# A change to a kernel

A Trainium2 kernel in raw Bass. Each change is traced through the code before it is run; then its result is given, and at the end why.

## The inputs

From the reference program:

~~~python
D_MODEL = 1024
BATCH = 1
SEQ = 512
DEPTH = 2
DEC_BATCH = 8
DEC_SEQ = 1
PAST_LEN = 256
PAGE_SIZE = 128
HEAD_DIM = 64
D_PLE = 256
A_HEADS = 8
A_BRANCHES = ((128, 1), (512, 4), (2048, 16))
A_WIN_MAX = max(w for w, _ in A_BRANCHES)
B_HEADS = 4
B_DK = 64
B_DV = 128
B_GATE_RANK = 16
B_GATE_TAU = 16.0
B_CHUNK = 64
C_HEADS = 16
C_KV_HEADS = 4
C_IDX_HEADS = 8
C_IDX_DIM = 64
C_TOPK_MAX = 256
D_FF = ((8 * D_MODEL + 3 * 256 - 1) // (3 * 256)) * 256
N_BUCKETS = 32
REL_MAX_DIST = A_WIN_MAX
BIAS_HEADS = max(A_HEADS, C_HEADS)
Q_BLOCK = 128
NORM_EPS = 1e-6
N_AB = (DEPTH + 1) // 2
N_C = DEPTH // 2
AB_SPLITS = (A_HEADS * HEAD_DIM, A_HEADS * HEAD_DIM, A_HEADS * HEAD_DIM,
             B_HEADS * B_DK, B_HEADS * B_DK, B_HEADS * B_DV, B_GATE_RANK, B_HEADS * B_DV)
C_SPLITS = (C_HEADS * HEAD_DIM, C_KV_HEADS * HEAD_DIM, C_KV_HEADS * HEAD_DIM,
            C_IDX_HEADS * C_IDX_DIM, C_IDX_DIM, C_IDX_HEADS)
~~~

The reference program's inputs, by name, type and shape:

~~~text
x_prompt: float32 [1, 512, 1024]
x_sample: float32 [8, 1, 1024]
cache_a_k: float32 [1, 8, 256, 8, 64]
cache_a_v: float32 [1, 8, 256, 8, 64]
state_b: float32 [1, 8, 4, 64, 128]
cache_c_k: float32 [1, 20, 128, 4, 64]
cache_c_v: float32 [1, 20, 128, 4, 64]
cache_c_ik: float32 [1, 20, 128, 64]
page_table: int32 [8, 2]
p_prompt: float32 [2, 1, 512, 256]
p_sample: float32 [2, 8, 1, 256]
rel_bias: float32 [32, 16]
g_mix: float32 [2, 1024]
w_in_ab: float32 [1, 1024, 3088]
a_q_norm: float32 [1, 64]
a_k_norm: float32 [1, 64]
b_gate_w2: float32 [1, 16, 256]
b_gate_b: float32 [1, 256]
b_out_norm: float32 [1, 128]
w_out_ab: float32 [1, 1024, 1024]
w_in_c: float32 [1, 1024, 2120]
c_q_norm: float32 [1, 64]
c_k_norm: float32 [1, 64]
c_ik_norm: float32 [1, 64]
w_out_c: float32 [1, 1024, 1024]
g_ffn: float32 [2, 1024]
w_ff1: float32 [2, 1024, 2816]
w_ff3: float32 [2, 1024, 2816]
w_ff2: float32 [2, 2816, 1024]
g_ple: float32 [2, 1024]
w_ple_gate: float32 [2, 1024, 1024]
w_ple_proj: float32 [2, 256, 1024]
~~~

## The kernel

This version passes the check below. Parts that the changes do not touch are left out, as marked.

~~~python
import math
from contextlib import ExitStack
import numpy as np
import concourse.bass as bass
from concourse import mybir
from concourse.alu_op_type import AluOpType as ALU
F32 = mybir.dt.float32
F32R = mybir.dt.float32r
I32 = mybir.dt.int32
ACT = mybir.ActivationFunctionType
AX = mybir.AxisListType
P = 128
DM, KC = 1024, 8
SEQ, NS = 512, 8
NT = SEQ + NS
HALF = NT // 2
DFF, FC = 2816, 22
DPLE = 256
HD = 64
# ... lines 20 to 26 left out
GC = 64
NCH = SEQ // GC
TOPK_P, TOPK_S = 128, 64
RW = 640
# ... lines 31 to 45 stand in the diff
W_UP0 = W_OUT0 + KC
W_DN0 = W_UP0 + 2 * FC
W_PR0 = W_DN0 + 3 * KC
W_G0 = W_PR0 + 2
W_C = W_G0 + KC
W_OUT1 = W_C + C_BLOCKS
W_UP1 = W_OUT1 + KC
W_DN1 = W_UP1 + 2 * FC
W_PR1 = W_DN1 + 3 * KC
W_G1 = W_PR1 + 2
Y_BQ, Y_BK, Y_BV, Y_V, Y_BG, Y_Q, Y_K = 0, 2, 4, 8, 12, 16, 20
# ... lines 57 to 66 left out
def build(nc, a):
    ctx = ExitStack()
    def sb(name, shape, dt=F32, scope=None):
        return (scope or ctx).enter_context(nc.sbuf_tensor(name, shape, dt))
    sems = {}
    def S(name):
        if name not in sems:
            sems[name] = ctx.enter_context(nc.semaphore(name))
        return sems[name]
    with ctx:
        x = sb("x", [P, KC, NT])
        act_hi = sb("act_hi", [P, KC, NT], F32R)
        act_lo = sb("act_lo", [P, KC, NT], F32R)
        w_raw = sb("w_raw", [P, 2, DM])
        w_hi = sb("w_hi", [P, 2, DM], F32R)
        w_lo = sb("w_lo", [P, 2, DM], F32R)
# ... lines 83 to 91 left out
        colsel = sb("colsel", [NS, P])
        sqsum = sb("sqsum", [P, NT])
# ... lines 94 to 99 stand in the diff
        nrs = sb("nrs", [P, NT])
        pt = (tmp[:, 0, 0:SEQ], tmp[:, 1, 0:SEQ], rs[:, 0, 0:SEQ], rs[:, 1, 0:SEQ])
# ... lines 102 to 213 left out
        owC = sb("owC", [P, 8, NS], scope=sC)
        sc8 = sb("sc8", [NS, NK], scope=sC)
# ... lines 216 to 221 stand in the diff
        v_sum = sb("v_sum", [P, 7, DM // 2], scope=sV)
        sV.close()
# ... lines 224 to 226 left out
        xn = sb("xn", [P, KC, NT], scope=sN)
# ... lines 228 to 230 left out
        p_raw = sb("p_raw", [P, 2, NT], scope=sP)
        p_hi = sb("p_hi", [P, 2, NT], F32R, scope=sP)
        p_lo = sb("p_lo", [P, 2, NT], F32R, scope=sP)
        t1_sum = sb("t1_sum", [P, 4, HALF], scope=sP)
# ... lines 235 to 243 stand in the diff
            return t[:, 4 * k:4 * k + 4, HALF * half:HALF * half + HALF]
        B11 = (act_quarter(act_hi, 0, 0), act_quarter(act_lo, 0, 0))
        T1 = (act_quarter(act_hi, 0, 1), act_quarter(act_lo, 0, 1))
        B21 = (act_quarter(act_hi, 1, 0), act_quarter(act_lo, 1, 0))
        B22 = (act_quarter(act_hi, 1, 1), act_quarter(act_lo, 1, 1))
# ... lines 249 to 294 stand in the diff
                UP_POOL += [("low", V_A12, f + 1)]
                UP_DVE += [("sum", V_S4, f + 1), ("low", V_S2, f + 1)]
            UP_ACT += [("e", f, 0), ("e", f, 1), ("e", f, 2)]
            UP_DVE += [("a", f)]
# ... lines 299 to 303 left out
        def count_of(order, l, *key):
            return len(order) * l + order.index(key) + 1
        def done(name, l, f):
            return count_of(UP_ORDER, l, name, f)
        def v_low_wait(eng, l, k, f):
            if k in MAIN:
                eng.wait_ge(S("up_pool"), count_of(UP_POOL, l, "low", k, f))
# ... lines 311 to 319 left out
        PS = ctx.enter_context(nc.psum_tensor("PS", [P, 8, 512], F32))
        def sample_out_a(r):
            return PS[HD * r:HD * r + HD, 6, 256:320].rearrange("p (t r b) -> p t r b", t=4, r=2)[:, :, r]
        def halves(t):
            return t.rearrange("p (h n) -> p h n", h=2)
        def slot(s):
            return PS[:, 2 * s:2 * s + 2, 0:HALF]
# ... lines 327 to 340 left out
        zeros_of = fresh.unsqueeze(1).to_broadcast([P, 2, SEQ])
        def three(t, third):
# ... lines 343 to 354 stand in the diff
            dict(b0=B_C, y=yC, n=C_BLOCKS, shift=0, normed=((4, 5, 8), (6, 8, 9), (10, 18, 11)),
                 order=tuple((n,) for n in range(C_BLOCKS)), y_rs=17),
# ... lines 357 to 378 left out
        def head_bias(queue, p, par, dst, h):
            src = bass.AP(tensor=a["rows"].tensor, offset=2 * h * RW + P - 1,
# ... lines 381 to 386 left out
        def _(sp):
# ... lines 388 to 404 left out
            def weights(b0, b1, place=0):
                def one(b, s):
                    sp.wait_ge(S("w_lo"), b - 1)
                    sp.dma_start(w_raw[:, s, :], a["w"][b + place if place else b]).then_inc(S(f"w_raw{s}"), 16)
                n = (b1 - b0) // 2
                if n:
                    with sp.Fori(0, n) as j:
                        for u in range(2):
                            one(j * 2 + (b0 + u), (b0 + u) % 2)
# ... lines 414 to 424 stand in the diff
                        v_low_wait(sp, who, V_A12, g)
                    else:
                        v_low_wait(sp, who, V_A22, g)
                sp.dma_start(v_raw[:, N % 3, :], a["w"][LAYERS[l]["w_up"] + n]).then_inc(S(f"v_raw{N % 3}"), 16)
            def down_weights(l, d):
                L = LAYERS[l]
                b, g = L["down"] + d, min(d // 4, 5)
                c0, n = GROUPS[g]
                many = 2 if g < 5 else 4
                m0 = many * (d - 4 * g)
                b0 = L["w_down"] + 3 * m0 + c0 // 8
                cols = slice(c0 % 8 * P, (c0 % 8 + n) * P)
                src = a["w"][b0:b0 + 3 * (many - 1) + 1:3, :, cols].rearrange("m p c -> p m c")
                sp.wait_ge(S("w_lo"), b - 1)
                sp.dma_start(w_raw[:, b % 2, :].rearrange("p (m c) -> p m c", m=many),
# ... lines 440 to 460 stand in the diff
                for d in range(FC - 2, DN):
                    down_weights(l, d)
                weights(L["gate"], L["gate"] + KC, L["w_gate"] - L["gate"])
                weights(L["gate"] + KC, end, end_place)
# ... lines 465 to 557 left out
        def _(pool):
# ... lines 559 to 564 left out
            def low(b, s):
                pool.wait_ge(S("w_hi"), b + 1)
                in_halves(w_lo[:, s, :], w_raw[:, s, :], w_hi[:, s, :].bitcast(F32),
                          ALU.subtract).then_inc(S("w_lo"), 1)
            def blocks(b0, n):
                with pool.Fori(0, n - 1, 2) as j:
                    for u in range(2):
                        low(j + (b0 + u + 2), (b0 + u) % 2)
# ... lines 573 to 614 left out
                finish(last, last)
            def last_low(l):
# ... lines 617 to 624 stand in the diff
                                   ALU.subtract).then_inc(S("up_pool"), 1)
            def ffn(l):
                L = LAYERS[l]
# ... lines 628 to 641 stand in the diff
                pool.wait_ge(S("w_lo"), L["down"] + DN)
                if l == 0:
                    blocks(L["down"] + DN - 2, KC)
                    low(B_C, B_C % 2)
                    pool.wait_ge(S("w_lo"), B_C + 2)
# ... lines 647 to 651 left out
            other = (slice(HD, P), slice(0, HD))
            own = (slice(0, HD), slice(HD, P))
            highs = [0]
            def split_high(t, *places):
                for hi in places:
                    pool.tensor_copy(hi, t).then_inc(S("A_hi"), 1)
# ... lines 658 to 664 left out
            def split_q(pair, par):
                hi, twin, lo, t = place_a(pair, par)
# ... lines 667 to 738 left out
        def _(pe):
# ... lines 740 to 776 left out
            def act_chunk(k):
                def wait(c):
                    pe.wait_ge(S("n_lo"), NORMED[k] + c + 1)
                return wait
# ... lines 781 to 870 left out
            def ffn(l):
                L = LAYERS[l]
                f0 = FREE_V * l + 1
                def out_block(j, u, **by):
                    pe.wait_ge(S("free_v"), j + (f0 + u))
                    block_products(j + (L["out"] + u), (L["out"] + u) % 2, u, by.get("chunks", EVERY), act_hi, act_lo,
                                   arrived=by.get("arrived"), step=by.get("step"))
# ... lines 878 to 894 left out
                for o in range(KC):
                    b = L["proj"] + o // 4
                    if o >= 2:
                        pe.wait_ge(S("up_act"), count_of(UP_ACT, l, "pp", o - 2))
                    block_products(b if o % 4 == 0 else None, b % 2, o % 2,
                                   [(o % 4 * 2 + c, c) for c in range(2)], p_hi, p_lo,
                                   inc="w_used" if o % 4 == 3 else "part")
                    if o == 2:
                        norm_sum(3 * l + 1)
# ... lines 904 to 910 stand in the diff
                    elif name == "P3":
# ... lines 912 to 927 stand in the diff
                                           start=fresh_bank and j == 0 and i == 0, stop=j == 3 and i == 2,
                                           skip_group_check=True)
                    mm.then_inc(S("u_p"), 1)
                def down(g, m):
# ... lines 932 to 934 left out
                    pe.wait_ge(S("w_lo"), b + 1)
                    pe.wait_ge(S("up_dve"), count_of(UP_DVE, l, "h_low", c0 + n - 1))
                    pe.wait_ge(S("free_v"), f0 + 8 + KC * g + m)
                    for half in range(2):
                        cols = slice(HALF * half, HALF * half + HALF)
                        for c in range(n):
                            j = m % (2 if g < 5 else 4) * n + c
                            place = (c0 + c) % KC
                            for i, (w, r) in enumerate(((w_hi, h_hi), (w_hi, h_lo), (w_lo, h_hi))):
                                mm = pe.matmul(PS[:, 4 + 2 * at + half, 0:HALF], w[:, b % 2, j * P:(j + 1) * P],
# ... lines 945 to 964 stand in the diff
                    down(4, m)
                for m in range(KC):
                    down(5, m)
# ... lines 968 to 979 left out
            def by_chunk(b, s, place, order, signals=0, arrived=None):
                pe.wait_ge(S("w_lo"), b + 1)
                for k, c in enumerate(order):
                    if arrived is not None:
                        arrived(c)
                    for half in range(2):
                        cols = slice(HALF * half, HALF * half + HALF)
# ... lines 987 to 1335 left out
        def _(act):
# ... lines 1337 to 1347 left out
            def high(b, s, slot_used=True):
                act.wait_ge(S(f"w_raw{s}"), b * 8 + (16 - 8 * s))
                if slot_used:
                    act.wait_ge(S("w_used"), b - 1)
                act.activation(w_hi[:, s, :], w_raw[:, s, :], ACT.Copy).then_inc(S("w_hi"), 1)
# ... lines 1353 to 1444 left out
            def ffn(l):
                L = LAYERS[l]
                v0 = FREE_V * l + 2
                for m in range(KC):
                    high(L["out"] + m + 2, (L["out"] + m) % 2)
                    if m == 0:
                        act.dma_start(p_raw[:], a["pT"][l]).then_inc(S("p_in"), 16)
                    if m == 3:
                        act.wait_ge(S("p_in"), 16 * (l + 1))
                        act.activation(p_hi[:], p_raw[:], ACT.Copy).then_inc(S("p_hi"), 1)
# ... lines 1455 to 1459 left out
                def project(o):
                    if o % 4 == 3:
                        act.wait_ge(S("w_used"), L["proj"] + o // 4 + 1)
# ... lines 1463 to 1484 stand in the diff
                        src = v_raw[:, N % 3, at:at + DM // 2]
                    else:
                        act.wait_ge(S("up_dve"), count_of(UP_DVE, l, "sum", k, f))
# ... lines 1488 to 1502 stand in the diff
                    act.activation(sqsum[:, HALF * (f % 2):HALF * (f % 2) + HALF], PS[:, BZ, 0:HALF],
# ... lines 1504 to 1550 stand in the diff
                        up_high(f + 1, V_S1)
                    gate_first(f)
# ... lines 1553 to 1560 stand in the diff
                high(L["down"] + DN - 3, (L["down"] + DN - 3) % 2)
                h_high(FC - 1)
                for b in range(L["down"] + DN - 2, L["down"] + DN):
# ... lines 1564 to 1869 left out
        def _(dve):
# ... lines 1871 to 1884 left out
            def low(k, c):
                g = (V_MIX, V_FFN, V_PLE)[k % 3] + KC * (k // 3) + c
                dve.wait_ge(S("n_hi"), NORMED[k] + c + 1)
                dve.scalar_tensor_tensor(act_lo[:, c, :], x[:, c, :], vecs[:, g:g + 1], act_hi[:, c, :].bitcast(F32),
                                         ALU.mult, ALU.subtract).then_inc(S("n_lo"), 1)
# ... lines 1890 to 1893 left out
            def attention(pairs, base, xs, ps, stat, bias, between=None):
# ... lines 1895 to 1904 left out
                def scale(i):
# ... lines 1906 to 1925 left out
            def ffn(l):
                L = LAYERS[l]
                clear_sum()
                for m in range(KC):
                    dve.wait_ge(S("w_used"), L["out"] + m + 1)
                    dve.tensor_tensor(halves(x[:, m, :]), slot(m % 2), halves(x[:, m, :]),
                                      ALU.add).then_inc(S("free_v"), 1)
                    if m < KC - 1:
# ... lines 1934 to 1942 stand in the diff
                    a11, a12 = v_raw[:, first_raw % 3, 0:half], v_raw[:, first_raw % 3, half:DM]
                    a21, a22 = v_raw[:, second_raw % 3, 0:half], v_raw[:, second_raw % 3, half:DM]
# ... lines 1945 to 1948 left out
                    elif k == V_S2:
                        dve.wait_ge(S("up_dve"), count_of(UP_DVE, l, "sum", V_S1, f))
                        t, u, op = v_sum[:, V_S1, :], a11, ALU.subtract
                    elif k == V_S4:
                        dve.wait_ge(S("up_dve"), count_of(UP_DVE, l, "sum", V_S2, f))
# ... lines 1954 to 1956 left out
                    dve.tensor_tensor(v_sum[:, k, :], t, u, op).then_inc(S("up_dve"), 1)
                def up_low(f, k):
                    if k == V_S1:
                        dve.wait_ge(S("up_dve"), count_of(UP_DVE, l, "sum", V_S2, f))
                    elif k == V_S2:
                        dve.wait_ge(S("up_dve"), count_of(UP_DVE, l, "sum", V_S4, f))
                    dve.wait_ge(S("up_act"), count_of(UP_ACT, l, "high", k, f))
                    dve.tensor_tensor(v_lo[:, k, :], v_sum[:, k, :], v_hi[:, k, :].bitcast(F32),
                                      ALU.subtract).then_inc(S("up_dve"), 1)
                def normalized(c):
                    g = V_FFN + KC * l + c
                    ins = dve.scalar_tensor_tensor(xn[:, c, :], x[:, c, :], vecs[:, g:g + 1], nrs[:], ALU.mult, ALU.mult)
                    ins.then_inc(S("up_dve"), 1)
                def moving_sum(i, c):
                    b11, b12 = xn[:, c:c + 2, first], xn[:, c:c + 2, second]
                    b21, b22 = xn[:, 4 + c:6 + c, first], xn[:, 4 + c:6 + c, second]
                    t = [s[:, c:c + 2, :] for s in t_sum]
                    if i == 1:
# ... lines 1975 to 1981 stand in the diff
                    else:
# ... lines 1983 to 1998 stand in the diff
                def combine(after, f, out, t, bank):
                    dve.wait_ge(S("u_p"), done(after, l, f))
                    dve.tensor_tensor(out, t, PS[:, bank, 0:HALF], ALU.add).then_inc(S("up_dve"), 1)
                def c22(f):
                    dve.wait_ge(S("up_dve"), count_of(UP_DVE, l, "p15", f))
                    combine("P7", f, sq[:, 1, second], p15, BX)
# ... lines 2005 to 2011 stand in the diff
                    combine("P5", f, p15, p1_of(f), BY)
                def snapshot_2(f):
# ... lines 2014 to 2024 stand in the diff
                    dve.tensor_tensor(h_lo[:, f % KC, :], tmp[:, 0, :], h_hi[:, f % KC, :].bitcast(F32),
                                      ALU.subtract).then_inc(S("up_dve"), 1)
                def down(g, m):
                    n = KC * g + m
                    if last_of_block(g, m):
                        dve.wait_ge(S("w_used"), down_block(l, g, m) + 1)
                    else:
                        dve.wait_ge(S("part"), d_place(l, g, m))
                    if g:
                        dve.wait_ge(S("free_v"), d0 + n - KC + 1)
                    dve.tensor_tensor(halves(x[:, m, :]), slot(2 + n % 2), halves(x[:, m, :]),
                                      ALU.add).then_inc(S("free_v"), 1)
                def block_low(b):
                    dve.wait_ge(S("w_hi"), b + 1)
                    s, n = b % 2, DM // 2
# ... lines 2040 to 2087 stand in the diff
                        up_low(f, V_S3)
                        if f - 1 >= DG:
# ... lines 2090 to 2111 stand in the diff
                        up_sum(f + 1, V_S3)
                c22(FC - 1)
                down(4, 2)
# ... lines 2115 to 2499 left out
def kernel(**inputs):
# ... lines 2501 to 2504 left out
    def blocks(w):
        k, m = w.shape
        pad = np.zeros((k, -m % P), f32)
        w = np.concatenate([w, pad], axis=1)
        return w.reshape(k // P, P, -1, P).transpose(2, 1, 0, 3).reshape(-1, P, k)
# ... lines 2510 to 2521 left out
        up = np.stack([blocks(i["w_ff1"][l]), blocks(i["w_ff3"][l])], axis=1)
        down = np.concatenate([i["w_ff2"][l], np.zeros((3 * DM - DFF, DM), f32)], axis=0)
# ... lines 2524 to 2531 left out
    by_chunk = [i[n][l].reshape(KC, P).T for n in ("g_mix", "g_ffn", "g_ple") for l in range(2)]
# ... lines 2533 to 2536 left out
        np.ones((P, 1), f32)], axis=1)
# ... lines 2538 to 2572 left out
    tensors["rows"] = nc.dram_tensor("scratch_rows", (24, 2, RW), F32, kind="Internal").ap()
# ... lines 2574 to 2588 left out
~~~

## The check

Each version is built for the chip and then run in the instruction-level simulator with its race detector on. The run must end, and the outputs must be finite and agree with the reference within bounds. A version can fail by a data race, a semaphore race, a deadlock, NaN or inf, wrong values, a read of memory that it has not written, or a refusal by the build. The simulator fills memory that was never written with NaN and refuses most reads of bytes that still belong to an earlier tile.

## Change 1, to the kernel above

~~~diff
--- before.py
+++ after.py
@@ -31,15 +31,19 @@
 AB_BLOCKS = 25
 C_BLOCKS = 18
 DG, DN = 4, 22
+FS = 4
+UP = 2 * FS
 B_AB = 0
 B_OUT0 = B_AB + AB_BLOCKS
 B_PR0 = B_OUT0 + KC
-B_D0 = B_PR0 + 2
+B_UP0 = B_PR0 + 2
+B_D0 = B_UP0 + UP
 B_G0 = B_D0 + DN
 B_C = B_G0 + KC
 B_OUT1 = B_C + C_BLOCKS
 B_PR1 = B_OUT1 + KC
-B_D1 = B_PR1 + 2
+B_UP1 = B_PR1 + 2
+B_D1 = B_UP1 + UP
 B_G1 = B_D1 + DN
 N_BLOCKS = B_G1 + KC
 W_OUT0 = AB_BLOCKS
@@ -94,6 +98,9 @@
         sq = sb("sq", [P, 2, NT])
         sR = ExitStack()
         t4_lo = sb("t4_lo", [P, 4, HALF], F32R, scope=sR)
+        sR.close()
+        sR = ExitStack()
+        t4_sum = sb("t4_sum", [P, 4, HALF], scope=sR)
         sR.close()
         rs = sb("rs", [P, 2, NT])
         tmp = sb("tmp", [P, 2, NT])
@@ -216,6 +223,9 @@
         wk8 = sb("wk8", [NS, NK], scope=sC)
         sC.close()
         t_hi = sb("t_hi", [P, 3, 4, HALF], F32R)
+        sT = ExitStack()
+        t23_sum = sb("t23_sum", [P, 2, 4, HALF], scope=sT)
+        sT.close()
         t_lo = sb("t_lo", [P, 2, 4, HALF], F32R)
         v_hi = sb("v_hi", [P, 7, DM // 2], F32R)
         sV = ExitStack()
@@ -235,9 +245,7 @@
         sP.close()
         h_lo = sb("h_lo", [P, KC, NT], F32R)
         pp = sb("pp", [P, KC, NT])
-        def quarters(t):
-            return t.rearrange("p i n -> p (i n)").rearrange("p (c n) -> p c n", c=4)
-        t_sum = (t1_sum[:], quarters(tmp[:]), quarters(sq[:]), quarters(p_raw[:]))
+        t_sum = (t1_sum[:], t23_sum[:, 0], t23_sum[:, 1], t4_sum[:])
         first, second = slice(0, HALF), slice(HALF, NT)
         V_A11, V_A12, V_A22, V_S1, V_S2, V_S4, V_S3 = range(7)
         def act_quarter(t, k, half):
@@ -249,46 +257,54 @@
         T2 = (t_hi[:, 0], t_lo[:, 0])
         T3 = (t_hi[:, 1], t_lo[:, 1])
         T4 = (t_hi[:, 2], t4_lo[:])
-        MOVING = ("B11", "T1", "B21", "T2", "B22", "T3", "T4")
-        moving = dict(zip(MOVING, (B11, T1, B21, T2, B22, T3, T4)))
+        moving = dict(B11=B11, T1=T1, B21=B21, T2=T2, B22=B22, T3=T3, T4=T4)
+        LATER = ("T2", "T3", "T4", "T1")
         def moving_place(name, c):
-            return 2 * MOVING.index(name) + c // 2 + 1
+            return KC + 2 * LATER.index(name) + c // 2 + 1
         PRODUCT = dict(P1=(V_A11, "B11", 2, True), P2=(V_A12, "B21", 2, False), P3=(V_S4, "B22", 1, False),
                        P4=(V_A22, "T4", 0, False), P5=(V_S1, "T1", 1, True), P6=(V_S2, "T2", 0, True),
                        P7=(V_S3, "T3", 0, False))
         BX, BY, BZ = 0, 1, 2
-        UP_ORDER = []
-        for f in range(FC):
-            UP_ORDER += [("P1", f)] + ([("P4", f - 1)] if f else []) + [(n, f) for n in ("P5", "P2", "P6", "P3", "P7")]
-        UP_ORDER.append(("P4", FC - 1))
         MAIN = (V_A11, V_A12, V_A22)
         SUMS = (V_S1, V_S2, V_S4, V_S3)
-        UP_POOL = [("low", k, 0) for k in MAIN]
-        UP_ACT = [("high", k, 0) for k in MAIN + SUMS]
-        UP_ACT += [("pp", o) for o in range(KC)]
-        UP_ACT += [("p1", 0)]
-        UP_DVE = [("sum", k, 0) for k in SUMS] + [("low", k, 0) for k in SUMS]
-        UP_DVE += [("xn", c) for c in range(4)] + [("t", 1, 0), ("t", 1, 2)] + [("xn", c) for c in range(4, KC)]
-        UP_DVE += [("t", 2, 0), ("t", 2, 2), ("p15", 0), ("t", 3, 0), ("t", 3, 2), ("u2", 0), ("t", 4, 0), ("t", 4, 2)]
-        UP_DVE += [("c12", 0)]
-        for f in range(FC):
+        UP_ORDER = [("B12", 0)]
+        for f in range(FS, FC):
+            UP_ORDER += [("P1", f)] + ([("P4", f - 1)] if f > FS else []) + [(n, f) for n in ("P5", "P2", "P6", "P3", "P7")]
+        UP_ORDER.append(("P4", FC - 1))
+        UP_POOL = [("low", k, FS) for k in MAIN]
+        UP_ACT = [("pp", o) for o in range(KC)]
+        UP_DVE = [("xn", c) for c in range(KC)] + [("t", 1, 0), ("t", 1, 2), ("t", 2, 0), ("t", 2, 2)]
+        for f in range(FS):
+            UP_ACT += [("e", f, i) for i in range(3)]
+            UP_DVE += [("low", k, FS) for k in SUMS] if f == FS - 1 else []
+            UP_DVE += [("a", f)]
+            if f == 0:
+                UP_DVE += [("t", 3, 0), ("t", 3, 2), ("t", 4, 0), ("t", 4, 2)]
+            if f == FS - 2:
+                UP_ACT += [("high", k, FS) for k in MAIN + SUMS]
+                UP_DVE += [("sum", k, FS) for k in SUMS]
+            UP_ACT += [("h_high", f)]
+            UP_DVE += [("h", f), ("h_low", f)]
+        for f in range(FS, FC):
             more = f + 1 < FC
-            if f:
-                UP_ACT += [("high", V_S3, f), ("p1", f)]
-                UP_DVE += [("c22", f - 1), ("low", V_S3, f), ("c21", f - 1), ("h", f - 1), ("p15", f)]
+            if f > FS:
+                UP_ACT += [("high", V_S3, f)]
+                UP_DVE += [("c22", f - 1), ("low", V_S3, f), ("c21", f - 1), ("h", f - 1)]
+            UP_ACT += [("p1", f)]
+            UP_DVE += [("p15", f)]
             if more:
                 UP_ACT += [("high", V_A11, f + 1)]
                 UP_POOL += [("low", V_A11, f + 1)]
                 UP_DVE += [("sum", V_S1, f + 1)]
-            if f:
+            if f > FS:
                 UP_ACT += [("high", V_A22, f), ("h_high", f - 1)]
                 UP_POOL += [("low", V_A22, f)]
-                UP_DVE += [("h_low", f - 1), ("u2", f)]
+                UP_DVE += [("h_low", f - 1)]
+            UP_DVE += [("u2", f)]
             if more:
                 UP_ACT += [("high", V_S1, f + 1)]
                 UP_DVE += [("sum", V_S2, f + 1), ("low", V_S1, f + 1)]
-            if f:
-                UP_DVE += [("c12", f)]
+            UP_DVE += [("c12", f)]
             UP_ACT += [("g0", f)]
             if more:
                 UP_ACT += [("high", V_A12, f + 1), ("high", V_S2, f + 1)]
@@ -343,12 +359,12 @@
             return (t[:, 0, :], t[:, 1, :], sq[:, third, 0:SEQ])
         xsA, psA3, xsC, psC3 = three(xA, 0), three(pA, 1), three(xC, 1), three(pC, 0)
         LAYERS = (
-            dict(out=B_OUT0, down=B_D0, proj=B_PR0, gate=B_G0, w_up=W_UP0, w_down=W_DN0, w_proj=W_PR0, w_gate=W_G0),
-            dict(out=B_OUT1, down=B_D1, proj=B_PR1, gate=B_G1, w_up=W_UP1, w_down=W_DN1, w_proj=W_PR1, w_gate=W_G1),
+            dict(out=B_OUT0, up=B_UP0, down=B_D0, proj=B_PR0, gate=B_G0, w_up=W_UP0, w_down=W_DN0, w_proj=W_PR0, w_gate=W_G0),
+            dict(out=B_OUT1, up=B_UP1, down=B_D1, proj=B_PR1, gate=B_G1, w_up=W_UP1, w_down=W_DN1, w_proj=W_PR1, w_gate=W_G1),
         )
         D_ALL = KC * len(GROUPS)
         FREE_V = 8 + D_ALL + 8
-        NORMED = (0, 8, 22, 30, 38, 52)
+        NORMED = (0, 8, 24, 32, 40, 56)
         IN = (
             dict(b0=B_AB, y=yA, n=AB_BLOCKS, shift=-1, normed=((17, 25, 0),),
                  order=((0,), (1,), (2,), (3, 9), *((n,) for n in range(9, AB_BLOCKS))), y_rs=0),
@@ -414,11 +430,10 @@
                 if 2 * n < b1 - b0:
                     one(b1 - 1, (b1 - 1) % 2)
             def up_block(l, n):
-                N, f = 2 * FC * l + n, n // 2
+                N = 2 * (FC - FS) * l + n - UP
                 if N >= 3:
                     old = N - 3
-                    F = old // 2
-                    who, g = F // FC, F % FC
+                    who, g = old // (2 * (FC - FS)), FS + old // 2 % (FC - FS)
                     sp.wait_ge(S("up_dve"), count_of(UP_DVE, who, "sum", V_S3, g))
                     if old % 2 == 0:
                         v_low_wait(sp, who, V_A11, g)
@@ -440,21 +455,21 @@
                              src).then_inc(S(f"w_raw{b % 2}"), 16)
             def layer_weights(l, end, end_place):
                 L = LAYERS[l]
-                weights(L["out"] + 2, L["out"] + 4, 46 * l)
+                weights(L["out"] + 2, L["proj"], (W_OUT1 - B_OUT1) * l)
+                weights(L["proj"], L["up"], L["w_proj"] - L["proj"])
+                weights(L["up"], L["up"] + 4, L["w_up"] - L["up"])
                 for name, n in ((("kv_out", 32), ("s_out", 16)) if l == 0 else (("kv_out", 80),)):
                     sp.wait_ge(S(name), n)
-                sp.wait_ge(S("w_used"), L["out"] + 1)
-                for n in range(3):
+                for n in range(UP, UP + 3):
                     up_block(l, n)
-                weights(L["out"] + 4, L["proj"], 46 * l)
-                weights(L["proj"], L["down"], L["w_proj"] - L["proj"])
-                up_block(l, 3)
-                for d in range(2):
-                    down_weights(l, d)
-                for f in range(FC):
+                weights(L["up"] + 4, L["down"], L["w_up"] - L["up"])
+                down_weights(l, 0)
+                up_block(l, UP + 3)
+                down_weights(l, 1)
+                for f in range(FS, FC):
                     if f + 2 < FC:
                         up_block(l, 2 * f + 4)
-                    if 4 <= f and f - 2 < DN:
+                    if f - 2 < DN:
                         down_weights(l, f - 2)
                     if f + 2 < FC:
                         up_block(l, 2 * f + 5)
@@ -617,8 +632,7 @@
                 b = IN[l]["b0"] + IN[l]["n"] + 1
                 low(b, b % 2)
             def up_low(l, f, k):
-                n = 2 * f + (k == V_A22)
-                place = (2 * FC * l + n) % 3
+                place = (2 * (FC - FS) * l + 2 * (f - FS) + (k == V_A22)) % 3
                 at = DM // 2 * (k != V_A11)
                 pool.wait_ge(S("up_act"), count_of(UP_ACT, l, "high", k, f))
                 pool.tensor_tensor(v_lo[:, k, :], v_raw[:, place, at:at + DM // 2], v_hi[:, k, :].bitcast(F32),
@@ -628,14 +642,15 @@
                 blocks(L["out"], KC // 2)
                 pool.wait_ge(S("p_hi"), l + 1)
                 in_halves(p_lo[:], p_raw[:], p_hi[:].bitcast(F32), ALU.subtract).then_inc(S("p_lo"), 1)
-                blocks(L["out"] + KC // 2, 2)
+                blocks(L["out"] + KC // 2, KC // 2 + UP - 2)
+                low(L["down"] - 2, (L["down"] - 2) % 2)
                 for k in MAIN:
-                    up_low(l, 0, k)
-                blocks(L["out"] + KC // 2 + 2, 2)
-                for f in range(FC):
+                    up_low(l, FS, k)
+                low(L["down"] - 1, (L["down"] - 1) % 2)
+                for f in range(FS, FC):
                     if f + 1 < FC:
                         up_low(l, f + 1, V_A11)
-                    if f:
+                    if f > FS:
                         up_low(l, f, V_A22)
                     if f + 1 < FC:
                         up_low(l, f + 1, V_A12)
@@ -904,7 +919,7 @@
                 pe.wait_ge(S("up_act"), count_of(UP_ACT, l, "pp", KC - 1))
                 def product(name, f):
                     k, other, bank, fresh_bank = PRODUCT[name]
-                    if name == "P1" and f:
+                    if name == "P1" and f > FS:
                         pe.wait_ge(S("up_act"), count_of(UP_ACT, l, "g0", f - 1))
                     elif name == "P2":
                         pe.wait_ge(S("up_act"), count_of(UP_ACT, l, "p1", f))
@@ -912,16 +927,16 @@
                         pe.wait_ge(S("up_dve"), count_of(UP_DVE, l, "p15", f))
                     elif name == "P4":
                         pe.wait_ge(S("up_dve"), count_of(UP_DVE, l, "c22", f))
-                    elif name == "P5" and f:
+                    elif name == "P5" and f > FS:
                         pe.wait_ge(S("up_dve"), count_of(UP_DVE, l, "c12", f - 1))
-                    elif name == "P6" and f:
+                    elif name == "P6" and f > FS:
                         pe.wait_ge(S("up_dve"), count_of(UP_DVE, l, "c21", f - 1))
                     elif name == "P7":
                         pe.wait_ge(S("up_dve"), count_of(UP_DVE, l, "u2", f))
                     v_low_wait(pe, l, k, f)
                     r_hi, r_lo = moving[other]
                     for j in range(4):
-                        if f == 0 and j % 2 == 0:
+                        if f == FS and other in LATER and j % 2 == 0:
                             pe.wait_ge(S("n_lo"), NORMED[3 * l + 1] + moving_place(other, j))
                         for i, (w, r) in enumerate(((v_hi, r_hi), (v_hi, r_lo), (v_lo, r_hi))):
                             mm = pe.matmul(PS[:, bank, 0:HALF], w[:, k, j * P:(j + 1) * P], r[:, j, :],
@@ -945,20 +960,42 @@
                                                r[:, place, cols], start=c == 0 and i == 0,
                                                stop=c == n - 1 and i == 2)
                     mm.then_inc(S("w_used" if last_of_block(g, m) else "part"), 1)
-                for f in range(FC):
+                def gate_and_value(f):
+                    for u in range(2):
+                        b = L["up"] + 2 * f + u
+                        if f:
+                            pe.wait_ge(S("up_dve"), count_of(UP_DVE, l, "ah"[u], f - 1))
+                        if f == 0 and u == 0:
+                            by_chunk(b, b % 2, 2, range(KC), arrived=act_chunk(3 * l + 1))
+                        elif f < FS - 1:
+                            block_products(b, b % 2, 2 + u, EVERY, act_hi, act_lo)
+                        else:
+                            second_half_first(b, 2 + u)
+                def second_half_first(b, place):
+                    pe.wait_ge(S("w_lo"), b + 1)
+                    for half in (1, 0):
+                        cols = slice(HALF * half, HALF * half + HALF)
+                        for c in range(KC):
+                            for i, (w, r) in enumerate(((w_hi, act_hi), (w_hi, act_lo), (w_lo, act_hi))):
+                                mm = pe.matmul(PS[:, 2 * place + half, 0:HALF], w[:, b % 2, c * P:(c + 1) * P],
+                                               r[:, c, cols], start=c == 0 and i == 0, stop=c == KC - 1 and i == 2)
+                            if place == 3 and half == 1 and c == 3:
+                                mm.then_inc(S("u_p"), 1)
+                    mm.then_inc(S("w_used"), 1)
+                for f in range(FS):
+                    gate_and_value(f)
+                for f in range(FS, FC):
                     g, m = f // DG - 1, 2 * (f % DG)
                     product("P1", f)
-                    if f:
+                    if f > FS:
                         product("P4", f - 1)
                     product("P5", f)
                     product("P2", f)
                     product("P6", f)
                     product("P3", f)
-                    if g >= 0:
-                        down(g, m)
+                    down(g, m)
                     product("P7", f)
-                    if g >= 0:
-                        down(g, m + 1)
+                    down(g, m + 1)
                 down(4, 4)
                 product("P4", FC - 1)
                 for m in range(5, KC):
@@ -1463,22 +1500,22 @@
                     else:
                         act.wait_ge(S("part"), 32 * l + o - o // 4 + 1)
                     act.activation(halves(pp[:, o, :]), slot(o % 2), ACT.Copy).then_inc(S("up_act"), 1)
+                def normal_high(c):
+                    act.wait_ge(S("up_dve"), count_of(UP_DVE, l, "xn", c))
+                    act.activation(act_hi[:, c, :], xn[:, c, :], ACT.Copy).then_inc(S("n_hi"), 1)
                 def moving_high(name, c):
-                    if name in ("B11", "B21", "B22"):
-                        k, half = int(name[1]) - 1, int(name[2]) - 1
-                        act.wait_ge(S("up_dve"), count_of(UP_DVE, l, "xn", 4 * k + c + 1))
-                        src = xn[:, 4 * k + c:4 * k + c + 2, HALF * half:HALF * half + HALF]
-                    else:
-                        i = int(name[1])
-                        act.wait_ge(S("up_dve"), count_of(UP_DVE, l, "t", i, c))
-                        src = t_sum[i - 1][:, c:c + 2, :]
-                    act.activation(moving[name][0][:, c:c + 2, :], src, ACT.Copy).then_inc(S("n_hi"), 1)
+                    i = int(name[1])
+                    act.wait_ge(S("up_dve"), count_of(UP_DVE, l, "t", i, c))
+                    if i == 1:
+                        act.wait_ge(S("u_p"), done("B12", l, 0))
+                    act.activation(moving[name][0][:, c:c + 2, :], t_sum[i - 1][:, c:c + 2, :],
+                                   ACT.Copy).then_inc(S("n_hi"), 1)
                 def up_high(f, k):
-                    F = FC * l + f
+                    F = (FC - FS) * l + f - FS
                     name = {V_A11: "P1", V_A12: "P2", V_A22: "P4", V_S1: "P5", V_S2: "P6", V_S4: "P3", V_S3: "P7"}[k]
-                    if f:
+                    if f > FS:
                         act.wait_ge(S("u_p"), done(name, l, f - 1))
-                    if k in (V_A11, V_A12, V_A22):
+                    if k in MAIN:
                         N = 2 * F + (k == V_A22)
                         act.wait_ge(S(f"v_raw{N % 3}"), 16 * (N // 3 + 1))
                         at = DM // 2 * (k != V_A11)
@@ -1488,15 +1525,20 @@
                         src = v_sum[:, k, :]
                     act.activation(v_hi[:, k, :], src, ACT.Copy).then_inc(S("up_act"), 1)
                 def gated(f):
-                    act.wait_ge(S("up_dve"), count_of(UP_DVE, l, "c12", f))
-                    act.wait_ge(S("up_act"), count_of(UP_ACT, l, "g0", f))
+                    if f < FS:
+                        act.wait_ge(S("w_used"), L["up"] + 2 * f + 1)
+                        a, e = slot(2), halves(sq[:, 0, :])
+                    else:
+                        act.wait_ge(S("up_dve"), count_of(UP_DVE, l, "c12", f))
+                        act.wait_ge(S("up_act"), count_of(UP_ACT, l, "g0", f))
+                        a, e = tmp[:, 1, :], sq[:, 0, :]
                     if f:
                         act.wait_ge(S("up_dve"), count_of(UP_DVE, l, "h", f - 1))
-                    e = count_of(UP_ACT, l, "e", f, 0)
-                    act.activation(sq[:, 0, :], tmp[:, 1, :], ACT.Exp, scale=-1.0).then_inc(S("up_act"), 1)
-                    act.wait_ge(S("up_act"), e)
+                    n = count_of(UP_ACT, l, "e", f, 0)
+                    act.activation(e, a, ACT.Exp, scale=-1.0).then_inc(S("up_act"), 1)
+                    act.wait_ge(S("up_act"), n)
                     act.activation(sq[:, 0, :], sq[:, 0, :], ACT.Ln, bias=vecs[:, V_ONE:V_ONE + 1]).then_inc(S("up_act"), 1)
-                    act.wait_ge(S("up_act"), e + 1)
+                    act.wait_ge(S("up_act"), n + 1)
                     act.activation(sq[:, 0, :], sq[:, 0, :], ACT.Exp, scale=-1.0).then_inc(S("up_act"), 1)
                 def first_products(f):
                     act.wait_ge(S("u_p"), done("P1", l, f))
@@ -1504,47 +1546,51 @@
                                    ACT.Copy).then_inc(S("up_act"), 1)
                 def gate_first(f):
                     act.wait_ge(S("u_p"), done("P2", l, f))
-                    if f:
-                        act.wait_ge(S("up_dve"), count_of(UP_DVE, l, "a", f - 1))
+                    act.wait_ge(S("up_dve"), count_of(UP_DVE, l, "a", f - 1))
                     act.activation(tmp[:, 1, first], PS[:, BZ, 0:HALF], ACT.Copy).then_inc(S("up_act"), 1)
                 def h_high(f):
                     act.wait_ge(S("up_dve"), count_of(UP_DVE, l, "h", f))
                     if f >= KC:
                         act.wait_ge(S("w_used"), L["down"] + 4 * (f // DG - 1))
                     act.activation(h_hi[:, f % KC, :], tmp[:, 0, :], ACT.Copy).then_inc(S("up_act"), 1)
-                act.wait_ge(S("w_used"), L["out"] + 1)
-                for k in MAIN + SUMS:
-                    up_high(0, k)
                 act.wait_ge(S("free_v"), v0 + KC)
                 square(3 * l + 1, KC - 1)
                 for o in range(3):
                     project(o)
                 norm(3 * l + 1)
                 project(3)
+                high(L["up"], L["up"] % 2)
                 act.wait_ge(S("w_used"), L["proj"])
-                moving_high("B11", 0)
-                project(4)
-                moving_high("B11", 2)
-                project(5)
-                moving_high("T1", 0)
-                moving_high("T1", 2)
-                project(6)
-                moving_high("B21", 0)
-                moving_high("B21", 2)
-                project(7)
-                moving_high("T2", 0)
-                moving_high("T2", 2)
-                first_products(0)
-                for name in ("B22", "T3", "T4"):
-                    moving_high(name, 0)
-                    moving_high(name, 2)
-                for f in range(FC):
-                    if f:
+                for o in range(4, KC):
+                    project(o)
+                    normal_high(o - 4)
+                high(L["up"] + 1, (L["up"] + 1) % 2)
+                for c in range(4, KC):
+                    normal_high(c)
+                for f in range(FS):
+                    b = L["up"] + 2 * f + 2
+                    high(b, b % 2)
+                    gated(f)
+                    if f == FS - 3:
+                        for name in ("T2", "T3", "T4"):
+                            moving_high(name, 0)
+                            moving_high(name, 2)
+                    elif f == FS - 2:
+                        for k in MAIN + SUMS:
+                            up_high(FS, k)
+                    elif f == FS - 1:
+                        moving_high("T1", 0)
+                        moving_high("T1", 2)
+                    if f < FS - 1:
+                        high(b + 1, (b + 1) % 2)
+                    h_high(f)
+                for f in range(FS, FC):
+                    if f > FS:
                         up_high(f, V_S3)
-                        first_products(f)
+                    first_products(f)
                     if f + 1 < FC:
                         up_high(f + 1, V_A11)
-                    if f:
+                    if f > FS:
                         up_high(f, V_A22)
                         h_high(f - 1)
                     if f + 1 < FC:
@@ -1553,8 +1599,7 @@
                     if f + 1 < FC:
                         up_high(f + 1, V_A12)
                         up_high(f + 1, V_S2)
-                    if f >= DG - 1:
-                        high(L["down"] + f - DG + 1, (L["down"] + f - DG + 1) % 2)
+                    high(L["down"] + f - DG + 1, (L["down"] + f - DG + 1) % 2)
                     gated(f)
                     if f + 1 < FC:
                         up_high(f + 1, V_S4)
@@ -1934,9 +1979,9 @@
                         add_squares(3 * l + 1, m)
                 d0 = FREE_V * l + 2 + 8
                 def up_sum(f, k):
-                    F = FC * l + f
+                    F = (FC - FS) * l + f - FS
                     name = {V_S1: "P5", V_S2: "P6", V_S4: "P3", V_S3: "P7"}[k]
-                    if f:
+                    if f > FS:
                         dve.wait_ge(S("u_p"), done(name, l, f - 1))
                     first_raw, second_raw = 2 * F, 2 * F + 1
                     half = DM // 2
@@ -1975,7 +2020,7 @@
                         dve.wait_ge(S("up_dve"), count_of(UP_DVE, l, "xn", c + 1))
                         args = b12, b11
                     elif i == 2:
-                        dve.wait_ge(S("up_dve"), count_of(UP_DVE, l, "xn", 4 + c + 1))
+                        dve.wait_ge(S("up_dve"), count_of(UP_DVE, l, "t", 1, c))
                         args = b22, t[0]
                     elif i == 3:
                         args = b22, b12
@@ -1983,16 +2028,15 @@
                         dve.wait_ge(S("up_dve"), count_of(UP_DVE, l, "t", 2, c))
                         args = b21, t[1]
                     dve.tensor_tensor(t[i - 1], *args, ALU.subtract).then_inc(S("up_dve"), 1)
+                def normal_low(c):
+                    dve.wait_ge(S("n_hi"), NORMED[3 * l + 1] + c + 1)
+                    dve.tensor_tensor(act_lo[:, c, :], xn[:, c, :], act_hi[:, c, :].bitcast(F32),
+                                      ALU.subtract).then_inc(S("n_lo"), 1)
                 def moving_low(name, c):
                     dve.wait_ge(S("n_hi"), NORMED[3 * l + 1] + moving_place(name, c))
-                    if name in ("B11", "B21", "B22"):
-                        k, half = int(name[1]) - 1, int(name[2]) - 1
-                        src = xn[:, 4 * k + c:4 * k + c + 2, HALF * half:HALF * half + HALF]
-                    else:
-                        src = t_sum[int(name[1]) - 1][:, c:c + 2, :]
                     hi, lo = moving[name]
-                    dve.tensor_tensor(lo[:, c:c + 2, :], src, hi[:, c:c + 2, :].bitcast(F32),
-                                      ALU.subtract).then_inc(S("n_lo"), 1)
+                    dve.tensor_tensor(lo[:, c:c + 2, :], t_sum[int(name[1]) - 1][:, c:c + 2, :],
+                                      hi[:, c:c + 2, :].bitcast(F32), ALU.subtract).then_inc(S("n_lo"), 1)
                 def p1_of(f):
                     return sqsum[:, HALF * (f % 2):HALF * (f % 2) + HALF]
                 p15, u2 = nrs[:, first], nrs[:, second]
@@ -2005,7 +2049,7 @@
                 def c21(f):
                     combine("P4", f, sq[:, 1, first], p1_of(f), BX)
                 def c12(f):
-                    dve.wait_ge(S("up_dve"), count_of(UP_DVE, l, *(("u2", f) if f else ("t", 4, 2))))
+                    dve.wait_ge(S("up_dve"), count_of(UP_DVE, l, "u2", f))
                     combine("P3", f, tmp[:, 1, second], u2, BY)
                 def snapshot_15(f):
                     dve.wait_ge(S("up_act"), count_of(UP_ACT, l, "p1", f))
@@ -2014,11 +2058,18 @@
                     combine("P6", f, u2, p1_of(f), BX)
                 def gated(f):
                     dve.wait_ge(S("up_act"), count_of(UP_ACT, l, "e", f, 2))
-                    dve.tensor_tensor(sq[:, 0, :], tmp[:, 1, :], sq[:, 0, :], ALU.mult).then_inc(S("up_dve"), 1)
+                    if f < FS:
+                        dve.tensor_tensor(halves(sq[:, 0, :]), slot(2), halves(sq[:, 0, :]), ALU.mult).then_inc(S("up_dve"), 1)
+                    else:
+                        dve.tensor_tensor(sq[:, 0, :], tmp[:, 1, :], sq[:, 0, :], ALU.mult).then_inc(S("up_dve"), 1)
                 def h_of(f):
+                    if f < FS:
+                        dve.wait_ge(S("up_dve"), count_of(UP_DVE, l, "a", f))
+                        dve.wait_ge(S("w_used"), L["up"] + 2 * f + 2)
+                        dve.tensor_tensor(halves(tmp[:, 0, :]), slot(3), halves(sq[:, 0, :]), ALU.mult).then_inc(S("up_dve"), 1)
+                        return
                     dve.wait_ge(S("up_dve"), count_of(UP_DVE, l, "c21", f))
-                    if f:
-                        dve.wait_ge(S("up_dve"), count_of(UP_DVE, l, "h_low", f - 1))
+                    dve.wait_ge(S("up_dve"), count_of(UP_DVE, l, "h_low", f - 1))
                     dve.tensor_tensor(tmp[:, 0, :], sq[:, 0, :], sq[:, 1, :], ALU.mult).then_inc(S("up_dve"), 1)
                 def h_low(f):
                     dve.wait_ge(S("up_act"), count_of(UP_ACT, l, "h_high", f))
@@ -2040,48 +2091,42 @@
                     dve.tensor_tensor(w_lo[:, s, 0:n], w_raw[:, s, 0:n], w_hi[:, s, 0:n].bitcast(F32), ALU.subtract)
                     dve.tensor_tensor(w_lo[:, s, n:DM], w_raw[:, s, n:DM], w_hi[:, s, n:DM].bitcast(F32),
                                       ALU.subtract).then_inc(S("w_lo"), 1)
-                for k in SUMS:
-                    up_sum(0, k)
-                for k in SUMS:
-                    up_low(0, k)
                 add_squares(3 * l + 1, KC - 1)
                 for name, n in ((("kv_out", 32), ("s_out", 16)) if l == 0 else (("kv_out", 80),)):
                     dve.wait_ge(S(name), n)
                 dve.wait_ge(S("n_rs"), 3 * l + 2)
-                for c in range(4):
+                normalized(0)
+                for c in range(1, KC):
                     normalized(c)
-                moving_low("B11", 0)
-                moving_sum(1, 0)
-                moving_low("B11", 2)
-                moving_sum(1, 2)
-                normalized(4)
-                normalized(5)
-                moving_low("T1", 0)
-                moving_low("T1", 2)
-                normalized(6)
-                normalized(7)
-                moving_sum(2, 0)
-                moving_low("B21", 0)
-                moving_sum(2, 2)
-                moving_low("B21", 2)
-                snapshot_15(0)
-                moving_low("T2", 0)
-                moving_low("T2", 2)
-                moving_sum(3, 0)
-                moving_low("B22", 0)
-                moving_sum(3, 2)
-                moving_low("B22", 2)
-                snapshot_2(0)
-                moving_sum(4, 0)
-                moving_low("T3", 0)
-                moving_sum(4, 2)
-                moving_low("T3", 2)
-                c12(0)
-                moving_low("T4", 0)
-                moving_low("T4", 2)
-                for f in range(FC):
-                    g, m = f // DG - 1, 2 * (f % DG)
-                    if f:
+                    normal_low(c - 1)
+                normal_low(KC - 1)
+                for i in (1, 2):
+                    for c in (0, 2):
+                        moving_sum(i, c)
+                for f in range(FS):
+                    if f == FS - 1:
+                        for k in SUMS:
+                            up_low(FS, k)
+                    gated(f)
+                    if f == 0:
+                        for i in (3, 4):
+                            for c in (0, 2):
+                                moving_sum(i, c)
+                    elif f == FS - 2:
+                        for k in SUMS:
+                            up_sum(FS, k)
+                    elif f == FS - 1:
+                        block_low(L["down"])
+                        moving_low("T1", 0)
+                        moving_low("T1", 2)
+                    h_of(f)
+                    h_low(f)
+                    if f == FS - 3:
+                        for name in ("T2", "T3", "T4"):
+                            moving_low(name, 0)
+                            moving_low(name, 2)
+                for f in range(FS, FC):
+                    if f > FS:
                         c22(f - 1)
                         if f - 1 >= DG:
                             down((f - 1) // DG - 1, 2 * ((f - 1) % DG))
@@ -2090,22 +2135,20 @@
                             down((f - 1) // DG - 1, 2 * ((f - 1) % DG) + 1)
                         c21(f - 1)
                         h_of(f - 1)
-                        snapshot_15(f)
+                    snapshot_15(f)
                     if f + 1 < FC:
                         up_sum(f + 1, V_S1)
-                    if f:
+                    if f > FS:
                         h_low(f - 1)
-                        snapshot_2(f)
+                    snapshot_2(f)
                     if f + 1 < FC:
                         up_sum(f + 1, V_S2)
                         up_low(f + 1, V_S1)
-                    if f:
-                        c12(f)
+                    c12(f)
                     if f + 1 < FC:
                         up_sum(f + 1, V_S4)
                         up_low(f + 1, V_S2)
-                    if f >= DG - 1:
-                        block_low(L["down"] + f - DG + 1)
+                    block_low(L["down"] + f - DG + 1)
                     gated(f)
                     if f + 1 < FC:
                         up_low(f + 1, V_S4)
~~~

### Trace

1. The diff in order.
- Constants: FS=4, UP=8; B_UP0/B_UP1 insert 8 blocks per layer in the w_raw/w_hi/w_lo stream.
- Buffers: t4_sum on the bytes of t4_lo, t23_sum on the bytes of t_lo; t_sum uses these and t1_sum.
- Orders: UP_ORDER, UP_POOL, UP_ACT and UP_DVE are rebuilt; LATER = T2, T3, T4, T1; NORMED gets 16 per FFN.
- SP: up blocks go through `weights`; v_raw starts at n=8.
- Pool: lows for the 8 up blocks, then `up_low(l, FS, k)` between the last two.
- PE: `gate_and_value`, `second_half_first`, slots 2 and 3 (banks 4-7), main loop from FS.
- ACT: `normal_high`, gated for f<FS, highs for up blocks, `high(down)` at f=3.
- DVE: `normal_low`, direct gated/h_of, `block_low(L["down"])` at f=3.

2. Counts. Per layer UP_ORDER has 1 + 18·7 = 127 entries; PE signals B12 once and 7 products for 18 f. UP_ACT issue: pp 0-7; e, then at f=2 seven highs, then h_high; from f=4 p1 and so on. This matches the list. UP_DVE issue: xn 0-7, t1, t2; f=0: a, t3, t4, h, h_low; f=2: a, sums, h, h_low; f=3: lows, a, h, h_low. This also matches. At f=4, p15, sum S1, u2, sum S2, low S1 and c12 agree. n_hi per FFN is 8+8=16, so NORMED 8→24 and 40→56 hold.

3. Is a sum destroyed before its last read? t23_sum[:,0] lies under T2's low. `moving_sum(4, ...)` reads it at f=0; `moving_low("T2")` overwrites it at f=1, later on DVE, in place on the same elements. ACT's high copy was awaited through n_hi. This closes.

   t1_sum is declared fourth in the sP scope: 3·1040 words precede it, so it would fall on h_lo chunks 6 and 7 if h_lo starts there. Those are written at f=6 and 7, after T1 is finished at f=3.

4. Is xn overwritten by h_hi? The placement between them is left out. Even if they share bytes, h_high(0) waits for ("h", 0), counted after t3 and t4, the last readers of xn. It closes.

5. T1 over act chunks 0-3, second half. `if i == 1: act.wait_ge(S("u_p"), done("B12", l, 0))`. PE signals at place 3, half 1, c=3. Later matmuls of half 1 read chunks 4-7, and half 0 reads other columns. The Trainium skill states that matmuls complete in program order, so earlier readers are finished. T1's low waits for that high. Closed.

6. PSUM. Slot 2 for f≥1 waits for ("a", f-1), after both ACT's exp and DVE's multiply; slot 3 waits for ("h", f-1). down(0,0) waits for h_low 3, after h 3. Products in banks 0-2 follow the wait for pp 7. No unordered bank access appears.

7. Pool lows. `blocks(L["out"], 4)` does out+2..out+5. `blocks(out+4, 10)` does out+6..out+15; since up = out+10, that ends at up+5. Then low(up+6), three `up_low(l, FS, k)`, then low(up+7). Eight up blocks are covered.

8. ACT highs. out+2..out+9 in the out loop, then up, up+1; f=0: up+2, up+3; f=1: up+4, up+5; f=2: up+6, seven up_highs, up+7; f=3: up+8=down. Each waits for `S("w_used"), b - 1`, so slot reuse is safe.

9. Who may increment w_lo, and in which order? PE waits `w_lo >= b + 1`, a plain count, so block b's low must be the (b+1)th increment. Pool increments for up+7; DVE increments for down in `block_low`. Does anything put DVE's increment after Pool's?

   DVE at f=3: four up_low (waits on up_act highs of FS), gated(3) (wait on e of 3), then `block_low(L["down"])`, whose only wait is `S("w_hi"), b + 1` = down+1.

   That w_hi increment is ACT's high(down). It waits for w_used ≥ down-1 = up+7, which is gate 3, block up+6. It also waits for the DMA of down, issued after `sp.wait_ge(S("w_lo"), b - 1)` = up+7 increments, that is, lows through block up+6 only.

   gated(3) on ACT waits for `L["up"] + 2 * f + 1` = up+7, gate 3 again, and for h 2. h 2 needs value 2, block up+5.

   So every ancestor of block_low(down) asks for Pool's low(up+6) at most. ACT's high(up+7) precedes high(down), but that enables Pool's low(up+7); it does not complete it.

10. Does a DVE wait elsewhere cover it? `moving_low("T1", 0)` waits for n_hi of T1, hence u_p B12, hence value 3, hence w_lo up+8. It stands after block_low, as does h_of(3). The sums of FS ran at f=2, before high(up+7) is even issued. None comes in time.

11. Consequence. Take up=35, l=0: B_OUT0=25, B_PR0=33, B_UP0=35, down=43. Value 3 is block 42, slot 0; PE waits for w_lo ≥ 43. With 42 increments present, Pool still has its three up_lows and low(42). DVE may finish block_low(43) first and bring w_lo to 43. PE's wait passes on DVE's increment, and it may read w_lo[:, 0] before Pool writes block 42's low part. SP's down_weights(1), which waits for 43, could likewise reload w_raw slot 0 while Pool still reads it.

    The earlier form had Pool's last lows at proj and proj+1, both used by PE before P1; the f=3 gated DVE work depended on those products, so the handover was ordered. The reverse handover has `pool.wait_ge(S("w_lo"), L["down"] + DN)`. The new Pool-to-DVE handover has no such link.

12. Remaining places. v_raw: N=3 waits for f=4's sum S3 and lows A11 and A12, all enabled at f=2; for l=1, N=36 has old=33, f=20. down_weights d=0, 1, then 2..19 in the loop and 20, 21 after. No cycle appears: SP's loads need earlier lows and sums, and PE's value 3 needs h 2. rs shares t4_sum's bytes, but its users are in left-out lines.

13. Forecast: the values, space and progress hold on an orderly schedule. The first fault met is at f=3 of layer 0: w_lo's 43rd increment may come from Pool or from DVE with nothing ordering them. A data race on w_lo slot 0 follows from it only on some schedules, while the ambiguous wait is there on all. A semaphore race is the likely report.

Verdict before the run: it fails with a semaphore race (chance of passing: 12 in 100).

### Result

The version failed with a semaphore race.

~~~text
SemaphoreRace: DVE (I-18604) increments semaphore 109:w_lo from 43 to 44 and is not ordered after SP (I-280)'s wait for it >= 43, which can be met by Pool (I-1924) (incremented it to 43) and also by this update: on hardware the wait may pass after either.
~~~

## Trying a fix

Steps 9 to 11 found this. In layer 0 `L["down"]` is 43: Pool's increment to 43 is block 42's low, DVE's from 43 to 44 is `block_low(L["down"])`, and SP's wait for 43 is `down_weights(l, 1)`. The repair must order DVE's increment after Pool's, in both layers.

~~~diff
--- before.py
+++ after.py
@@ -2117,4 +2117,5 @@
                             up_sum(FS, k)
                     elif f == FS - 1:
+                        dve.wait_ge(S("w_lo"), L["down"])
                         block_low(L["down"])
                         moving_low("T1", 0)
~~~

Only Pool can supply the count that DVE now awaits, so DVE's increment follows every increment that the waits of SP and PE for 43 count, which makes it safe for both. Pool's last low needs `high(b + 1, ...)` at `f == FS - 2` and sums that DVE has already made, so no cycle appears. Layer 1 gets the same order. The remaining risk is a fault hidden behind this one, most likely in bytes shared with left-out lines. Chance of passing: 82 in 100.

The patched version passed the check.

The run confirms that one wait before `block_low(L["down"])` closes the reported race, with no deadlock and no second fault in the simulator; the patched version was not run on a chip. It is a cure and keeps the whole change. DVE gives up the freedom to make block 43's low ahead of Pool's low of block 42. Layer 1 has the same handover and gets the same wait.

## Why change 1 failed

The deciding rule comes from the race report: a wait for a count must not be open to two updates that nothing orders. An increment that the wait did not count is safe when it is ordered after the wait, or after the increments that the wait counted. The new wait gives the second order.

Before the change, PE had used Pool's last lows, of `proj` and `proj+1`, before the products that DVE's f=3 work awaited.

A chip can be harmed (not run): the Trainium skill calls the engines independent, so PE could read a stale `w_lo` slot 0, or SP could reload `w_raw` slot 0 under Pool.

The trace in hindsight. The forecast was right, and steps 9 and 10 decided it. The recounts of 35, 43, 127 entries in `UP_ORDER`, 10 lows from `blocks(out+4, 10)`, and old=33 giving f=20 all hold. Step 11 also named the SP wait for 43 that the message reports. The data race on slot 0 that steps 11 and 13 mention has the same root, and the patched version does not have it. Its pass also settles, for the simulator, the doubts that steps 3, 4 and 12 left on unseen placement: `h_lo`, `h_hi` over `xn`, and the users of `rs`. Those three rested partly on left-out lines.

To carry over. When a change alters the work around a handover of one counted semaphore from one incrementing engine to another, check every wait that the old engine's last increments are meant to meet. The new engine's first increment must be ordered after that wait, or after the increments that the wait counts; being ordered after its own inputs is not enough.
